# A change to a kernel

A Trainium2 kernel in Tile. Each change is traced through the code before it is run; then its result is given, and at the end why.

## The inputs

From the reference program:

~~~python
D_MODEL = 1024
BATCH = 1
SEQ = 1024
DEPTH = 1
CHUNK = 64
LEFT_CHUNKS = 8
BAND = (LEFT_CHUNKS + 1) * CHUNK
HEAD_DIM = 64
A_HEADS = 8
A_WIDTH = A_HEADS * HEAD_DIM
REL_CLIP = 256
B_HEADS = 4
B_QK_WIDTH = B_HEADS * 2 * HEAD_DIM
B_V_WIDTH = B_HEADS * 2 * HEAD_DIM
ROPE_THETA = 500000.0
ROT_DIM = HEAD_DIM // 4
D_FF = 2816
Q_BLOCK = 128
EPS = 1e-6
NEG = -1e30
IN_SIZES = (A_WIDTH, A_WIDTH, A_WIDTH, B_QK_WIDTH, B_QK_WIDTH, B_V_WIDTH, D_MODEL, D_MODEL)
IN_WIDTH = sum(IN_SIZES)
IN_SPLITS = np.cumsum(IN_SIZES)[:-1].tolist()
kernel_name = 'hybrid_chunk_diff_macaron'
_first_inputs = setup_inputs
_narrow_inputs = setup_inputs
~~~

The reference program's inputs, by name, type and shape:

~~~text
x: float32 [1, 1024, 1024]
g_ffn1: float32 [1, 1024]
w_ffn1_gu: float32 [1, 1024, 5632]
w_ffn1_down: float32 [1, 2816, 1024]
g_mix: float32 [1, 1024]
w_in: float32 [1, 1024, 5120]
qn_a: float32 [1, 64]
kn_a: float32 [1, 64]
rel_bias: float32 [1, 513, 8]
qn_b: float32 [1, 64]
kn_b: float32 [1, 64]
lambda_q1: float32 [1, 64]
lambda_k1: float32 [1, 64]
lambda_q2: float32 [1, 64]
lambda_k2: float32 [1, 64]
g_subln: float32 [1, 128]
w_up_a: float32 [1, 512, 1024]
w_up_b: float32 [1, 512, 1024]
w_out: float32 [1, 1024, 1024]
g_ffn2: float32 [1, 1024]
w_ffn2_gu: float32 [1, 1024, 5632]
w_ffn2_down: float32 [1, 2816, 1024]
g_final: float32 [1, 1024]
~~~

## The kernel

This version passes the check below. Parts that the changes do not touch are left out, as marked.

~~~python
import heapq
import math
from collections import deque
from contextlib import ExitStack
import numpy as np
import concourse.bass as bass
import concourse.tile as tile
from concourse import mybir
from concourse.masks import make_identity
from concourse._compat import with_exitstack
F32 = mybir.dt.float32
F32R = mybir.dt.float32r
# ... lines 13 to 17 left out
P = 128
S = 1024
D = 1024
NT = S // P
NK = D // P
# ... lines 23 to 25 left out
CHUNK = 64
NEG = -1e30
EPS = 1e-6
# ... lines 29 to 31 left out
WIN = 5
NW = 6
ORDER_A = "F F S0 V F T00 T01 F S1 F T10 T11 F"
ORDER_B = "S0 T0 T1 S1 F F F V E F F F F"
SPACE = 3000
HSTART, HSPACE = 5500, 2500
SUMS, LASTWAIT, LATE = 5000, 4000, 1500
# ... lines 39 to 45 stand in the diff
    def __init__(self, lag, steps):
        self.lag, self.steps = lag, list(steps)
        self.arm()
    def arm(self):
        if self.steps:
            self.lag.later(self.steps[0][0], self.step)
# ... lines 52 to 58 left out
class Lag:
    def __init__(self, nc):
        self.nc, self.now, self.queue, self.busy, self.n = nc, 0.0, [], False, 0
        self.users, self.rings = {}, {}
    def matmul(self, ps, lhs, rhs, **flags):
        self.nc.tensor.matmul(ps, lhs, rhs, **flags)
        self.now += max(rhs.shape[-1], 256) / 2.4
        self.poll()
    def transpose(self, ps, x, ident):
        self.nc.tensor.transpose(ps, x, ident)
        self.now += x.shape[-1] / 1.2
    def later(self, ns, fn):
        self.n += 1
        heapq.heappush(self.queue, (self.now + ns, self.n, fn))
    def chain(self, keys, *steps):
        chain = Chain(self, steps)
        for key in keys:
            self.users.setdefault(key if isinstance(key, tuple) else id(key), []).append(chain)
    def settle(self, *keys):
        for key in keys:
            for chain in self.users.pop(key if isinstance(key, tuple) else id(key), []):
                chain.finish()
    def tile(self, pool, shape, dtype, tag, bufs):
        ring = self.rings.setdefault((id(pool), tag), [])
        if len(ring) == bufs:
            self.settle(ring.pop(0))
        t = pool.tile(shape, dtype, name=tag, tag=tag, bufs=bufs)
        ring.append(t)
        return t
    def poll(self, all=False):
# ... lines 89 to 91 left out
        while self.queue and (all or self.queue[0][0] <= self.now):
            heapq.heappop(self.queue)[2]()
        self.busy = False
class Weights:
    def __init__(self, nc, pool, pe):
        self.nc, self.pool, self.pe = nc, pool, pe
        self.srcs, self.items, self.marks = [], [], {}
        self.raw, self.rooms, self.parts, self.n_done, self.at = [], [], [], 0, 0.0
# ... lines 100 to 102 left out
        self.others, self.returned = set(), None
# ... lines 104 to 108 left out
    def add(self, src, split):
# ... lines 110 to 113 left out
    def load(self, n=1):
        while n and self.places and len(self.raw) < len(self.srcs):
            place = self.places.popleft()
            if place in self.lent and len(self.raw) >= self.limit:
                self.give_back(place)
                continue
            if place in self.others and len(self.raw) >= self.others_limit:
                self.others.remove(place)
                self.returned(place[1])
                continue
            src, split = self.srcs[len(self.raw)]
            pool, tag = place if place in self.others else (self.pool, place)
# ... lines 126 to 128 left out
            self.rooms.append(place)
            n -= 1
    def more(self, pool, tags, limit, returned):
        places = [(pool, tag) for tag in tags]
        self.others.update(places)
# ... lines 134 to 136 left out
    def give_back(self, place):
        slot = self.lent.pop(place)
        if slot not in self.lent.values():
            self.free.append(slot)
            self.pe.later(0, self.next)
    def split(self, lo_engine=None):
# ... lines 143 to 148 left out
        slot = self.free.popleft()
        wh = self.pool.tile([P, 1024], F32R, name="wh", tag=f"wh{slot}")
        wl = self.pool.tile([P, 1024], F32R, name="wl", tag=f"wl{slot}")
        ws, at = [], 0
# ... lines 153 to 156 left out
        def high():
            for w, h, l in ws:
                self.nc.scalar.copy(h, w)
        def low():
            for w, h, l in ws:
                (lo_engine or self.nc.vector).tensor_tensor(l, w, h.bitcast(F32), op=ALU.subtract)
            for r in frees:
                self.places.append(self.rooms[r])
# ... lines 165 to 170 left out
    def get(self, i):
        while len(self.parts) <= i:
            self.next()
        wh, wl, chain, _ = self.parts[i]
        chain.finish()
        return wh, wl
    def done(self, n=1):
        for _ in range(n):
            self.free.append(self.parts[self.n_done][3])
            self.n_done += 1
            self.at = max(self.at + SPACE, self.pe.now)
            self.pe.later(self.at - self.pe.now, self.next)
    def next(self):
        n, limit = self.marks.get(len(self.parts), (0, 0))
        if n and self.free:
            self.marks[len(self.parts)] = (n - 1, limit)
            slot, self.limit = self.free.popleft(), limit
            for part in "hl":
# ... lines 189 to 191 left out
        elif self.free:
            self.split()
@with_exitstack
def kernel_body(ctx, tc, io, out):
    nc = tc.nc
    cp = ctx.enter_context(tc.tile_pool(name="cp", bufs=1))
    wp = ctx.enter_context(tc.tile_pool(name="wp", bufs=1))
    xp = ctx.enter_context(tc.tile_pool(name="xp", bufs=1))
    dp = ctx.enter_context(tc.tile_pool(name="dp", bufs=1, space=DRAM))
    fl = ctx.enter_context(tc.tile_pool(name="fl", bufs=1, space=PSUM))
    ctx.enter_context(tc.manual_schedule())
    pe = Lag(nc)
    ident = cp.tile([P, P], F32, name="ident")
    mhalf = cp.tile([P, 8], F32, name="mhalf")
    nc.vector.memset(mhalf, -0.5)
    warm = cp.tile([P, 1], F32, name="warm")
# ... lines 208 to 213 stand in the diff
    g_d = dp.tile([NT, P, 2, D], F32, name="g_d")
    o_d = {n: dp.tile([P, 2, 4, S], F32, name="o" + n + "_d") for n in "ab"}
    rope_d = dp.tile([P, 4 * NT * ROT], F32, name="rope_d")
    EW = 768
    ER = 32
    band_d = dp.tile([8, EW], F32, name="band_d")
    e_d = dp.tile([8, ER, EW], F32, name="e_d")
    h_d = dp.tile([PLAIN, P, S], F32, name="h_d")
    hq_d = dp.tile([7 * sum(GROUPS), P, 512], F32, name="hq_d")
    x2_d = dp.tile([S, D], F32, name="x2_d")
# ... lines 224 to 229 left out
        for tag, (cols, bufs) in tags.items():
# ... lines 231 to 238 left out
    def pairs():
        f = PLAIN
# ... lines 241 to 244 left out
    pools, paired_end = {}, {}
    def ffn_weights(w_gu, w_down):
        def block(o):
            return w_gu[:, o : o + P].rearrange("(k p) f -> p k f", p=P), NK
        def differences(j, g, u):
            (g0, g1), (u0, u1) = [(w[:, :512], w[:, 512:]) for w in (weights.raw[g], weights.raw[u])]
            t = pools["ffn"].tile([P, 1024], F32, name="tw", tag=f"x{4 + j}")
            if j == 0:
                nc.gpsimd.tensor_tensor(t[:, :512], u0, g0, op=ALU.subtract)
                nc.gpsimd.tensor_tensor(t[:, 512:], u1, t[:, :512], op=ALU.subtract)
            else:
                nc.gpsimd.tensor_tensor(t[:, :512], u1, u0, op=ALU.subtract)
                nc.gpsimd.tensor_tensor(t[:, 512:], g1, pools["t2"], op=ALU.subtract)
            pools["t2"] = t[:, 512:]
            return t
        def down_operand(p, top, bottom, ts, i):
            def piece():
                (b11, b12), (b21, b22) = [(w[:, :512], w[:, 512:]) for w in (weights.raw[top], weights.raw[bottom or top])]
                engine = nc.gpsimd
                if p == 5:
                    ts[i] = pools["T"][:, i] if i < 4 else pe.tile(pools["ffn"], [P, 512], F32, "sg", 3)
                    engine.tensor_tensor(ts[i], b12, b11, op=ALU.subtract)
                elif p == 6:
                    engine.tensor_tensor(ts[i], b22, ts[i], op=ALU.subtract)
                elif p == 4:
                    engine.tensor_tensor(ts[i], b21, ts[i], op=ALU.subtract)
                elif p == 3:
                    engine.tensor_tensor(b12, b22, b12, op=ALU.subtract)
                return {1: b11, 2: b21, 3: b22, 7: b12}.get(p, ts.get(i))
            if p == 1:
                return lambda: weights.raw[top][:, :512], top, [], 0
            return piece, top if p == 5 else bottom, {3: [bottom], 7: [top]}.get(p, []), p in (3, 4, 5, 6)
        first = len(weights.items)
        for f in range(NF):
            if f < PLAIN:
                weights.add(*block(f * P))
                weights.add(*block(FF + f * P))
            else:
                g, u = weights.source(*block(f * P)), weights.source(*block(FF + f * P))
                weights.item(lambda g=g: [weights.raw[g]], g, [], 0)
                for j in range(2):
# ... lines 286 to 290 left out
        for tops, bottoms in pairs():
            top, bottom = [[weights.source(*row(f)) for f in fs] for fs in (tops, bottoms)]
            ts = {}
            for p in PRODUCTS:
                for i in range(len(tops)):
                    operands.append(down_operand(p, top[i], bottom[i], ts, i))
        paired_end[first] = len(weights.srcs)
        for i in range(0, len(operands), 2):
# ... lines 299 to 301 left out
            weights.item(
                lambda both=both: [piece() for piece, _, _, _ in both],
                max(needs for _, needs, _, _ in both),
                [r for _, _, frees, _ in both for r in frees],
                2 * max(made for _, _, _, made in both),
            )
        for f in range(PLAIN):
            weights.add(*row(f))
        return first
    def column_group(w, col):
        src = w[:, col : col + 512].rearrange("(q k p) f -> q p k f", p=P, k=2)
        first = len(weights.items)
        for q in range(src.shape[0]):
            weights.add(src[q], 2)
        return first
# ... lines 317 to 322 left out
    def mm3(ps, terms, start=True, stop=True):
# ... lines 324 to 331 left out
    def new_xT(half):
        for part in "hl":
# ... lines 334 to 338 left out
    def transpose_into_xT(y, t, k0, bank="t"):
        c = (t % 4) * P
        ps = banks[bank]()
        for k in range(4):
            pe.transpose(ps[:, k * P : (k + 1) * P], y[:, k * P : (k + 1) * P], ident)
        ps3 = ps.rearrange("p (a b) -> p a b", a=4)
        hi = xT["h", t // 4, k0 // 4][:, :, c : c + P]
        lo = xT["l", t // 4, k0 // 4][:, :, c : c + P]
        pe.chain(
            (ps, ("xT", t)),
            (150, lambda: nc.scalar.copy(hi, ps3)),
            (1300, lambda: nc.vector.tensor_tensor(lo, ps3, hi.bitcast(F32), op=ALU.subtract)),
        )
        return ps
    def rstd_of(pool, ss, n, width, tag):
        r = pool.tile([P, width], F32, name=tag, tag=tag, bufs=4)
        nc.gpsimd.tensor_scalar(r, ss, 1.0 / n, EPS, op0=ALU.mult, op1=ALU.add)
        nc.gpsimd.tensor_tensor(r, r, mhalf[:, :width], op=ALU.pow)
        return r
    def gain_row(pool, name, queue=nc.gpsimd):
        g = pool.tile([P, D], F32, name="gain", tag="gain", bufs=1)
        queue.dma_start(g, io[name].partition_broadcast(P))
        return g
    class Norm:
        def __init__(self, pool, x_t, g, place=None):
            self.pool, self.x, self.g, self.y, self.place, self.scaled = pool, x_t, g, None, place, False
        def stats(self):
            if self.y is None:
                pe.settle(self.x)
                self.y = self.place if self.place is not None else pe.tile(self.pool, [P, D], F32, "xn", 2)
                ss = self.pool.tile([P, 1], F32, name="ss", tag="ss", bufs=4)
                nc.scalar.activation(self.y, self.x, AF.Square, accum_out=ss)
                self.r = rstd_of(self.pool, ss, D, 1, "rs")
        def scale(self):
            self.stats()
            if not self.scaled:
                self.scaled = True
                nc.vector.scalar_tensor_tensor(self.y, self.x, self.r, self.g, op0=ALU.mult, op1=ALU.mult)
        def into_xT(self, t, sums=None):
            self.scale()
            ps = [
                transpose_into_xT(self.y[:, kk * 512 : (kk + 1) * 512], t, 4 * kk, "fill" if sums and t % 2 else "t")
                for kk in range(2)
            ]
            if sums:
                sums(t, *ps)
    def ffn(pool, base, x_d, begin, when, after, gain, beside):
# ... lines 386 to 388 left out
        def product(ps, w, col, moving, start=True, stop=True):
            wh, wl = weights.get(w)
# ... lines 391 to 394 left out
        def plain():
            n_half = 0
            for half in range(2):
                if half == 0:
                    place_sums()
                for f in range(PLAIN):
                    spans = [(0, 256), (256, 512)] if half == f == 0 and len(when) > 4 else [(0, 512)]
                    for c0, c1 in spans:
# ... lines 403 to 414 left out
                        def store(f=f, o=half * 512 + c0, n=c1 - c0, h=h):
                            nc.sync.dma_start(h_d[f, :, o : o + n], h)
# ... lines 417 to 427 left out
                ts = [pool.tile([P, 2, 512], F32R, name="S", tag=tag) for tag in tag.split()]
# ... lines 429 to 459 left out
            ts = [pool.tile([P, 2, 512], F32, name="S", tag=tag) for tag in ("x6", "x7")]
# ... lines 461 to 469 left out
        def last_sum():
            s4 = sums_of["S4"]
            parts = [xt_tile(part, 1, 0) for part in "hl"]
            sums_of[4] = [(parts[0][:, k, :], parts[1][:, k, :]) for k in range(4)]
            for k in range(4):
                def high(k=k):
                    nc.scalar.copy(sums_of[4][k][0], s4[k])
                def low(k=k):
                    h, l = sums_of[4][k]
                    nc.vector.tensor_tensor(l, s4[k], h.bitcast(F32), op=ALU.subtract)
                pe.chain((("S4",),), (5000 + 1200 * k, high), (3470, low))
        def block(f):
# ... lines 482 to 484 left out
            pe.settle(("one in use", f - 1))
            one = pool.tile([P, D], F32, name="gain", tag="gain", bufs=1)[:, :512]
            p1 = bank()
            product(p1, g, 0, quarter(0, 0))
            pe.chain((p1, ("one", f)), (150, lambda: nc.scalar.copy(one, p1)))
            m = f - PLAIN
            h = hs[f] = pe.tile(pool, [P, S], F32, "x6", 1) if m % 3 == 2 else pe.tile(pool, [P, S], F32, "xn", 2)
# ... lines 492 to 495 left out
            def add2():
                pe.settle(("one", f))
                nc.vector.tensor_tensor(h0, p2, one, op=ALU.add)
# ... lines 499 to 502 left out
            def add6():
                pe.settle(("one", f))
                nc.vector.tensor_tensor(a, p6, one, op=ALU.add)
            pe.chain((p6, ("a", f), ("one in use", f), a), (150, add6))
            b = pe.tile(pool, [P, 512], F32, "sg", 3)
            if f == NF - 1:
                hidden.rooms.extend(("e0", "e1", "e2"))
                hidden.load()
                for i in range(3):
                    pe.later(HSTART + 2600 * i, hidden.next)
# ... lines 513 to 515 left out
            if f == NF - 1:
                weights.more(pool, ["e3", "e4", "e5", "e6", "e7"], paired_end[base], hidden.returned)
            def add5():
                pe.settle(("a", f))
                nc.vector.tensor_tensor(b, p5, a, op=ALU.add)
# ... lines 521 to 524 left out
            def add7():
                pe.settle(("b", f))
                nc.vector.tensor_tensor(a, p7, a, op=ALU.add)
                nc.vector.tensor_tensor(c, p5, a, op=ALU.add)
# ... lines 529 to 532 left out
            def add4():
                pe.settle(("c", f))
                nc.vector.tensor_tensor(a, p4, a, op=ALU.add)
            pe.chain((p4, a, ("h", f)), (150, add4), (795, lambda: nc.scalar.activation(h1, a, AF.Silu)))
            p3 = bank()
            pe.settle(("S4",))
            product(p3, u, 512, sums_of[4])
            weights.done()
            def add3():
                nc.vector.tensor_tensor(b, p3, b, op=ALU.add)
            def times0():
                pe.settle(("h", f))
                nc.vector.scalar_tensor_tensor(h0, h0, 0.5, b, op0=ALU.mult, op1=ALU.mult)
                nc.vector.scalar_tensor_tensor(h1, h1, 0.5, c, op0=ALU.mult, op1=ALU.mult)
            def store():
                if m % 2 == 0:
                    nc.sync.dma_start(hidden.place(m // 2, 1), h0)
                    return
                top = hs[f - 1]
                a11, a21, a12, a22 = top[:, :512], top[:, 512:], h0, h1
                for p, a in ((2, a12), (4, a22)):
                    nc.sync.dma_start(hidden.place(m // 2, p), a)
                def sums():
                    nc.gpsimd.tensor_tensor(a22, a21, a22, op=ALU.add)
                    nc.gpsimd.tensor_tensor(a21, a11, a21, op=ALU.subtract)
                    nc.gpsimd.tensor_tensor(a11, a22, a11, op=ALU.subtract)
                    nc.gpsimd.tensor_tensor(a12, a12, a11, op=ALU.subtract)
                def put():
                    for p, a in ((5, a22), (7, a21), (6, a11), (3, a12)):
                        nc.sync.dma_start(hidden.place(m // 2, p), a)
                pe.chain((("pair", m // 2), top, h), (SUMS, sums), (6500, put))
            pe.chain((p3, b, c, h, ("stored", f)), (150, add3), (600, times0), (1300, store))
        x, acc = {}, {}
        class Hidden:
            def __init__(self):
                self.n = 7 * sum(GROUPS)
                self.raw, self.rooms, self.parts, self.at, self.n_done, self.n_last = [], deque(), [], 0.0, 0, 0
                self.operands = [(sum(GROUPS[:n]) + i, p) for n, g in enumerate(GROUPS) for p in PRODUCTS for i in range(g)]
                self.at_operand = {op: j for j, op in enumerate(self.operands)}
            def place(self, pair, p):
                return hq_d[self.at_operand[pair, p]]
            def returned(self, tag):
                self.rooms.append(tag)
                self.load()
            def load(self):
                while self.rooms and 2 * len(self.raw) < self.n:
                    j, tag = 2 * len(self.raw), self.rooms.popleft()
                    for pair, _ in self.operands[j : j + 2]:
                        pe.settle(("stored", PLAIN + 2 * pair), ("stored", PLAIN + 2 * pair + 1), ("pair", pair))
                    raw = pool.tile([P, 2, 512], F32, name="raw", tag=tag)
                    nc.sync.dma_start(raw, hq_d[j : j + 2].rearrange("j p c -> p j c"))
                    self.raw.append((raw, tag))
                if 2 * len(self.raw) == self.n:
                    self.load_last()
            def load_last(self):
# ... lines 588 to 602 stand in the diff
                    return
                for part in self.parts[-4:]:
                    part[1].finish()
                t = xt_tile("hl"[m % 2], 0, m % 4 // 2, shape=(P, 2, 2, 512))
                raw, tag = self.raw[m]
                def high():
                    nc.scalar.copy(t[:, 0], raw)
                def low():
                    nc.vector.tensor_tensor(t[:, 1], raw, t[:, 0].bitcast(F32), op=ALU.subtract)
                    self.rooms.append(tag)
                    self.load()
                self.parts.append((t, Chain(pe, [(0, high), (1100, low)])))
            def get(self, j):
                while len(self.parts) <= j // 2:
                    self.next()
                t, chain = self.parts[j // 2]
                chain.finish()
                return t[:, 0, j % 2], t[:, 1, j % 2]
            def done(self):
# ... lines 622 to 628 stand in the diff
            return raw
        def residual(c):
            raw = pe.tile(pool, [P, D], F32, "xn", 2)[:, :512]
            nc.sync.dma_start(raw, x_d[c * P : (c + 1) * P, :512])
            pe.chain(
                (raw, x[c]),
                (4000, lambda: nc.gpsimd.tensor_tensor(x[c][:, :512], x[c][:, :512], raw, op=ALU.add)),
            )
        def quarter_sums(n, p, c, ps):
            first, end = n == 0, n == len(GROUPS) - 1
            c11, c12 = x[c][:, :512], x[c][:, 512:]
            c21, c22 = x[4 + c][:, :512], x[4 + c][:, 512:]
            u2, a5, a7 = [acc[i][:, c] for i in (2, 5, 7)]
            def plus(to, what, by=None, engine=nc.vector):
                return lambda: engine.tensor_tensor(to, by if by is not None else to, what, op=ALU.add)
# ... lines 644 to 652 stand in the diff
                to = a5 if p == 5 else a7
                now = [copy(to, ps) if first else plus(to, ps)]
            else:
                now = [plus(c21 if p == 4 else c12, ps)]
            pe.settle(("acc", c))
            pe.chain((ps, x[c], x[4 + c], ("acc", c)), *zip((300, 0), now))
            if end and p == 5:
                pe.chain((x[4 + c], ("acc", c)), (900, plus(c22, a5, engine=nc.gpsimd)))
# ... lines 661 to 671 stand in the diff
            for t in range(NT):
                x[t] = pool.tile([P, D], F32, name="x", tag=f"x{t}")
            for i, place in ((2, ("h", 1, 1)), (5, ("l", 1, 1)), (7, ("h", 1, 0))):
                acc[i] = xp.tile([P, 4, 512], F32, name="acc", tag="xT%s%d%d" % place)
            pools["T"] = xp.tile([P, 4, 512], F32, name="T", tag="xTl10")
            pe.later(HSPACE, hidden.next)
            n_product = 0
            for n, g in enumerate(GROUPS):
                for p in PRODUCTS:
# ... lines 681 to 683 left out
                    for i in range(g):
                        (hh, hl), (wh, wl) = hidden.get(j), weights.get(first + j // 2)
                        ws = slice(j % 2 * 512, (j % 2 + 1) * 512)
                        for c in range(4):
                            cs = slice(c * P, (c + 1) * P)
                            mm3(ps[c], [(hh[:, cs], hl[:, cs], wh[:, ws], wl[:, ws])], start=i == 0, stop=i == g - 1)
                        j += 1
                        if j % 2 == 0 or j == hidden.n:
                            hidden.done()
                            weights.done()
                    for c in range(4):
                        quarter_sums(n, p, c, ps[c])
                    if n == 0 and p in (2, 5):
# ... lines 697 to 705 stand in the diff
            first = nth
            for t in range(NT):
                ts = slice(t * P, (t + 1) * P)
                for c in range(2):
                    cs = slice(c * 512, (c + 1) * 512)
                    ps = banks["mm"]()
                    for i, f in enumerate(fs):
                        pe.settle(("hl", f))
                        hh, hl = last[f]
                        wh, wl = weights.get(first + i)
                        mm3(ps, [(hh[:, ts], hl[:, ts], wh[:, cs], wl[:, cs])], start=i == 0, stop=i == len(fs) - 1)
                        if t == NT - 1 and c == 1:
                            weights.done()
# ... lines 719 to 727 stand in the diff
        plain()
        nth += 2 * PLAIN
        last_sum()
        for f in range(PLAIN, NF):
            if f >= 6 and beside:
                beside.pop(0)()
            block(f)
        paired()
        down(range(PLAIN), after)
    ph1 = ExitStack()
    fp = ph1.enter_context(tc.tile_pool(name="fp1", bufs=1, reuse_waits="tile"))
    pools["ffn"] = fp
    psum_stage("pp1", mm=(512, 4), t=(512, 2))
    x = [fp.tile([P, D], F32, name="x", tag=f"x{t}") for t in range(NT)]
    def load_x(t):
        nc.sync.dma_start(x[t], io["x"][0, t * P : (t + 1) * P, :])
    nc.scalar.activation(warm, mhalf[:, 0:1], AF.Silu)
    load_x(0)
    g1 = gain_row(fp, "g_ffn1", nc.sync)
# ... lines 747 to 752 left out
    for t in range(4, NT):
# ... lines 754 to 756 left out
    early = [fp.tile([P, D], F32, name="early", tag=f"e{t}") for t in range(4)]
    norms = [Norm(fp, x[t], g1, early[t] if t < 4 else None) for t in range(NT)]
    norms[0].stats()
    norms[1].stats()
    norms[0].scale()
    norms[1].scale()
    norms[0].into_xT(0)
    pe.poll(all=True)
    norms[2].stats()
    weights.split(nc.gpsimd)
    norms[1].into_xT(1)
    pe.poll(all=True)
    norms[2].scale()
    norms[3].stats()
    weights.split()
    new_xT(1)
    rest = list(range(2, NT))
    def begin1(sums):
        t = rest.pop(0)
        norms[t].into_xT(t, sums if t >= 4 else None)
        if t == 3:
            while len(weights.parts) < 2 * PLAIN:
                weights.split()
            for i in range(2 * PLAIN, NW):
                pe.later(3000 * i, weights.next)
        if t + 1 < NT:
            pe.later(0, norms[t + 1].scale)
        if t + 2 < NT:
            pe.later(600, norms[t + 2].stats)
    gm = []
    def after1(t, xt):
        if t == 0:
# ... lines 789 to 800 stand in the diff
            at = [0]
            def columns(n):
                at[0] += n
                return room[:, at[0] - n : at[0]]
            return columns
        def load_rows(self):
# ... lines 807 to 810 left out
            columns = self.place()
# ... lines 812 to 819 left out
        def make_rows(self):
            for j in range(2):
                nc.gpsimd.memset(cg[j * HD : j * HD + ROT, 2:4], 1.0)
            for i, factor in ((0, 1.0 / math.sqrt(HD)), (2, 1.0 / math.sqrt(HD)), (4, 1.0 - LAMBDA_INIT)):
                nc.gpsimd.tensor_scalar(cg[:, i : i + 1], cg[:, i : i + 1], factor, 1.0, op0=ALU.mult, op1=ALU.mult)
# ... lines 825 to 828 left out
            for i, (a, b) in enumerate(self.lam):
                nc.vector.tensor_tensor(a, a, b, op=ALU.mult)
                nc.vector.reduce_sum(lam[:, i : i + 1], a, axis=AX.X)
            nc.scalar.activation(lam, lam, AF.Exp)
            nc.vector.tensor_tensor(nlam, lam[:, 1:2], lam[:, 0:1], op=ALU.subtract)
            nc.vector.tensor_scalar(nlam, nlam, -LAMBDA_INIT, None, op0=ALU.add)
        def load_rope(self):
            nc.sync.dma_start(e_d, band_d.unsqueeze(1).to_broadcast([8, ER, EW]))
            columns = self.place()
            self.cs = columns(2 * NT * HALF).rearrange("p (c t e) -> p c t e", c=2, t=NT)
# ... lines 839 to 843 left out
            self.rope = columns(4 * NT * ROT)
        def make_rope(self):
            tables = self.rope.rearrange("p (n c t e) -> p n c t e", n=2, c=2, t=NT)
            for n in range(2):
                ct, st = tables[:, n, 0], tables[:, n, 1]
                for j in range(2):
                    own = self.gr[n][:, j * HALF : (j + 1) * HALF].unsqueeze(1).to_broadcast([P, NT, HALF])
                    other = self.gr[n][:, (1 - j) * HALF : (2 - j) * HALF].unsqueeze(1).to_broadcast([P, NT, HALF])
                    js = slice(j * HALF, (j + 1) * HALF)
                    nc.vector.tensor_tensor(ct[:, :, js], self.cs[:, 0], own, op=ALU.mult)
                    nc.vector.tensor_tensor(st[:, :, js], self.cs[:, 1], other, op=ALU.mult)
                nc.vector.tensor_scalar(st[:, :, :HALF], st[:, :, :HALF], -1.0, None, op0=ALU.mult)
            nc.sync.dma_start(rope_d, self.rope)
    beside = Beside()
    ffn(fp, base_ffn1, io["x"][0], begin1, WHEN1, after1, lambda: gm.append(gain_row(fp, "g_mix", nc.sync)), [beside.load_rows, beside.make_rows, beside.load_rope, beside.make_rope])
    gains = {n: cg[:, i : i + 1] for i, n in enumerate(("qa", "ka", "qb", "kb"))}
    gsub = cg[:, 4:5]
    held = []
    def project_all(cols, evac):
        for col in cols:
# ... lines 864 to 869 stand in the diff
                    mm3(ps, [(xs("h", k, t), xs("l", k, t), wh[:, cs], wl[:, cs])], start=k == 0, stop=k == NK - 1)
                    if t == NT - 1 and k % 2 == 1:
                        weights.done()
                    if k == NK - 1:
                        evac(col, t, ps)
                    yield
    def evac_group(col, t, ps):
        if "ap" not in pools:
# ... lines 878 to 883 left out
    def steps(n):
        for _ in range(n):
            next(filler, None)
    steps(8)
    pe.poll(all=True)
    ph1.close()
    ph2 = ExitStack()
    ap = pools["ap"] = ph2.enter_context(tc.tile_pool(name="ap", bufs=1, reuse_waits="tile"))
    rope_t = ap.tile([P, 4 * NT * ROT], F32, name="rope_t")
    nc.sync.dma_start(rope_t, rope_d)
    rope_t = rope_t.rearrange("p (n c t e) -> p n c t e", n=2, c=2, t=NT)
    rope = {n: (rope_t[:, i, 0], rope_t[:, i, 1]) for i, n in enumerate(("qb", "kb"))}
    def qk_evac(n, t, ps):
        rot = n in rope
        qn = pe.tile(ap, [P, 512], F32, "qn", 2)
        q3 = qn.rearrange("p (h d) -> p h d", d=HD)
# ... lines 900 to 910 stand in the diff
            )
        def rotate():
            ct, st = rope[n]
            a = ap.tile([P, 8, ROT], F32, name="ra", tag="ra", bufs=1)
            b = ap.tile([P, 8, ROT], F32, name="rb", tag="rb", bufs=1)
            for j in range(2):
                nc.gpsimd.tensor_tensor(
# ... lines 918 to 920 left out
                    op=ALU.mult,
                )
            nc.gpsimd.tensor_tensor(a, q3[:, :, :ROT], ct[:, t : t + 1, :].to_broadcast([P, 8, ROT]), op=ALU.mult)
            nc.gpsimd.tensor_tensor(q3[:, :, :ROT], a, b, op=ALU.add)
        def transposed():
            pt = banks["t"]()
            for u in range(4):
                pe.transpose(pt[:, u * P : (u + 1) * P], qn[:, u * P : (u + 1) * P], ident)
            stg = pe.tile(ap, [P, 2, 512], F32R, "stg", 2)
            def high():
                nc.scalar.activation(stg[:, 0], pt, AF.Copy, scale=gains[n])
            def low():
                nc.vector.scalar_tensor_tensor(
                    stg[:, 1], pt, gains[n], stg[:, 0].bitcast(F32), op0=ALU.mult, op1=ALU.subtract
                )
            def store():
                for part in range(2):
                    nc.sync.dma_start(
                        qk_d[n][:, part, :, t * P : (t + 1) * P],
                        stg[:, part].bitcast(F32).rearrange("p (u s) -> p u s", u=4),
                    )
            pe.chain((pt, stg, qn), (128, high), (901, low), (800, store))
        turn = [(775, rotate), (4320, transposed)] if rot else [(600, transposed)]
        pe.chain((ps, qn), (579, square), (814, reduce), (750, root), (2591, normed), *turn)
    def v_evac(n, t, ps):
        heads = 8 if n == "va" else 4
        stg = pe.tile(ap, [P, 1024], F32R, "stg", 2)
        sv = stg.rearrange("p (h c d) -> p h c d", h=heads, c=2)
# ... lines 949 to 956 stand in the diff
        pool, tag, bufs = pools["gate"]
        gs = pe.tile(pool, [P, 512], F32, tag, bufs)
# ... lines 959 to 965 stand in the diff
    def load_keys(a, u, j, half):
        k = ap.tile([P, 512], F32R, name="uk", tag="uk", bufs=6)
        for r in range(2):
            nc.sync.dma_start(
                k[r * HD : (r + 1) * HD, :].bitcast(F32),
                qk_d["k" + a][j * HD : (j + 1) * HD, r, u, half * 512 : (half + 1) * 512],
# ... lines 972 to 991 left out
    def transposed_parts(p, n, hi, lo, keys):
# ... lines 993 to 996 left out
        pe.chain(
            (pt, *keys),
            (250, lambda: nc.scalar.copy(hi, pt3)),
            (184 + 120 * n, lambda: nc.vector.tensor_tensor(lo, pt3, hi.bitcast(F32), op=ALU.subtract)),
        )
    class PairA:
# ... lines 1003 to 1015 left out
        def load_v(cls, h):
            if h in cls.v or h >= 8:
                return
            v = cls.v[h] = ap.tile([P, NT, P], F32R, name="uv", tag="uv", bufs=3)
# ... lines 1020 to 1035 left out
        def score(self, i):
            sp = pools["sp"]
# ... lines 1038 to 1050 left out
            def biased():
                nc.vector.tensor_tensor_reduce(
                    out=p, in0=ps[:, k0 * P : (b + 1) * P], in1=bias[:, (WIN - nk) * P :], scale=-1.0, scalar=3e38,
                    op0=ALU.add, op1=ALU.min, accum_out=m[:, 0:1],
                )
            def exp():
                nc.scalar.activation(p, p, AF.Exp, bias=m[:, 0:1], scale=-1.0, accum_out=m[:, 1:2])
            def scale():
                nc.vector.reciprocal(m[:, 2:3], m[:, 1:2])
                nc.gpsimd.tensor_scalar(p, p, m[:, 2:3], 1.0, op0=ALU.mult, op1=ALU.mult)
            pe.chain((ps, whole), (0, biased), (568 + 140 * nk, exp), (680 + 120 * nk, scale))
        def transpose(self, i, part):
            if i == 0 and part == 0:
                sp = pools["sp"]
# ... lines 1065 to 1067 left out
            pe.settle(whole)
# ... lines 1069 to 1072 left out
        def values(self):
            h, b = self.h, self.b
            v = self.v[h]
            pe.settle(self.ph)
# ... lines 1077 to 1080 left out
            for kb in range(self.k0, b + 2):
                at = [i for i, (_, k0, nk, _) in enumerate(self.p) if k0 <= kb < k0 + nk]
# ... lines 1083 to 1108 left out
    class ItemB:
# ... lines 1110 to 1181 left out
        def values(self):
# ... lines 1183 to 1190 left out
            on = self.on = sp_tile([P, P], "on", 2)
            sq = sp_tile([P, P], "sqo", 1)
            ss = sp_tile([P, 1], "sso", 4)
            box = {}
# ... lines 1195 to 1267 left out
    pe.poll(all=True)
    def load_bias(h):
# ... lines 1270 to 1276 left out
        last = WIN * P - CHUNK
# ... lines 1278 to 1282 left out
    with tc.tile_pool(name="sa", bufs=1, reuse_waits="tile") as sp:
# ... lines 1284 to 1287 left out
        pe.poll(all=True)
        psum_stage("pp3", s=(1024, 1), t=(512, 3), o=(512, 1))
        run_a([PairA(h, b) for h in range(8) for b in range(0, NT, 2)])
        pe.poll(all=True)
    with tc.tile_pool(name="sb", bufs=1, reuse_waits="tile") as sp:
# ... lines 1293 to 1295 left out
        pe.poll(all=True)
    ph2.close()
    fp = ctx.enter_context(tc.tile_pool(name="fp3", bufs=1, reuse_waits="tile"))
    pools["ffn"] = fp
    psum_stage("pp5", mm=(512, 4), t=(512, 2))
    pools["gate"] = (fp, "sg", 3)
    oT = {}
    for t in range(NT):
        oT["a", t] = fp.tile([P, 2, 4, P], F32R, name="oa", tag=f"x{t}")
        oT["b", t] = fp.tile([P, 2, 4, P], F32R, name="ob", tag=f"e{t}")
# ... lines 1306 to 1311 left out
    def load_gates(c, t):
        if c < 2 and (c, t) not in gates:
            if (c, t) == (0, 2):
                gates[c, t] = fp.tile([P, 2, 512], F32, name="gain", tag="gain", bufs=1)
            else:
                gates[c, t] = pe.tile(fp, [P, 2, 512], F32, "xn", 2)
# ... lines 1318 to 1323 left out
    for _ in filler:
# ... lines 1325 to 1327 left out
    for t in range(4, NT):
# ... lines 1329 to 1332 left out
    def product(n, c, t):
        ps = up[n, c, t] = bank()
        o = oT[n, t]
        first = base_up + 4 * c + (0 if n == "a" else 2)
        for k in range(4):
            (wh, wl), cs = weights.get(first + k // 2), slice((k % 2) * 512, (k % 2 + 1) * 512)
            mm3(ps, [(o[:, 0, k, :], o[:, 1, k, :], wh[:, cs], wl[:, cs])], start=k == 0, stop=k == 3)
            if t == NT - 1 and k % 2 == 1:
                weights.done()
        if c == 1 and n == "a":
            x[t] = fp.tile([P, D], F32, name="x", tag=f"x{t}")
# ... lines 1344 to 1347 left out
    for c in range(2):
        for t in range(AHEAD):
            product("a", c, t)
        for t in range(NT):
            if t + AHEAD < NT:
# ... lines 1353 to 1356 left out
            y = pe.tile(fp, [P, 512], F32, "sg", 3)
            def gate(i, n, c=c, t=t, gt=gt):
                nc.vector.tensor_tensor(gt[:, i], up[n, c, t], gt[:, i], op=ALU.mult)
            def both(y=y, gt=gt, c=c, t=t):
                pe.settle(up["a", c, t], up["b", c, t])
                nc.vector.tensor_tensor(y, gt[:, 0], gt[:, 1], op=ALU.add)
                if (c, t) != (0, 2):
                    first = t + 3 if c == 0 and t < 2 else t + 2
                    load_gates(c + first // NT, first % NT)
                else:
                    g2.append(gain_row(fp, "g_ffn2"))
# ... lines 1368 to 1377 left out
    for c in range(2):
        cs = slice(c * 512, (c + 1) * 512)
        for t in range(NT):
            if c == 1 and t == NT - 1:
                norms[3].into_xT(3)
            ps = bank()
            pe.settle(("yT", t), ("xT", t))
            o = (t % 4) * P
            for k in range(NK):
                (wh, wl), ks = weights.get(base_out + 4 * c + k // 2), slice((k % 2) * 512, (k % 2 + 1) * 512)
                yh, yl = [yT[part, t // 4, k // 4][:, k % 4, o : o + P] for part in "hl"]
                mm3(ps, [(yh, yl, wh[:, ks], wl[:, ks])], start=k == 0, stop=k == NK - 1)
                if t == NT - 1 and k % 2 == 1:
                    weights.done()
            def add(t=t, cs=cs, ps=ps):
                nc.vector.tensor_tensor(x[t][:, cs], x[t][:, cs], ps, op=ALU.add)
            def store(t=t):
                nc.sync.dma_start(x2_d[t * P : (t + 1) * P, :], x[t])
            pe.chain((ps, x[t]), (150, add), *([(650, store)] if c == 1 else []))
            if c == 1:
                norms[t] = Norm(fp, x[t], g2[0])
                if 4 <= t < NT - 1:
                    if t == 4:
                        new_xT(0)
                    norms[t - 4].into_xT(t - 4)
                if t >= 2:
                    pe.chain((), (300, norms[t - 2].stats), (2000, norms[t - 2].scale))
    new_xT(1)
    rest2 = list(range(4, NT))
    def begin2(sums):
        t = rest2.pop(0)
        norms[t].into_xT(t, sums)
        if t + 2 < NT:
            pe.chain((), (300, norms[t + 2].stats), (2000, norms[t + 2].scale))
# ... lines 1412 to 1420 stand in the diff
    "x": (1, S, D), "g_ffn1": (1, D), "w_ffn1_gu": (1, D, 2 * FF), "w_ffn1_down": (1, FF, D), "g_mix": (1, D),
    "w_in": (1, D, 5120), "qn_a": (1, HD), "kn_a": (1, HD), "qn_b": (1, HD), "kn_b": (1, HD),
    "lambda_q1": (1, HD), "lambda_k1": (1, HD), "lambda_q2": (1, HD), "lambda_k2": (1, HD),
    "g_subln": (1, 2 * HD), "w_up_a": (1, 512, D), "w_up_b": (1, 512, D), "w_out": (1, D, D),
    "g_ffn2": (1, D), "w_ffn2_gu": (1, D, 2 * FF), "w_ffn2_down": (1, FF, D), "g_final": (1, D),
}
def _rope_table():
    pos = np.arange(S, dtype=np.float32)
# ... lines 1429 to 1431 left out
def kernel(**inputs):
# ... lines 1433 to 1436 left out
    def add(name, a):
        arrays[f"in_{name}"] = a
        io[name] = nc.dram_tensor(f"in_{name}", a.shape, F32, kind="ExternalInput").ap()
    for name in _SHAPES:
        add(name, np.ascontiguousarray(inputs[name]))
    add("rel_rev", np.ascontiguousarray(np.asarray(inputs["rel_bias"])[0, ::-1, :].T))
    add("rope", _rope_table())
    out = nc.dram_tensor("out_dram", (S, D), F32, kind="ExternalOutput").ap()
# ... lines 1445 to 1447 left out
    return np.asarray(r.results[0]["out_dram"]).reshape(1, S, D)
~~~

## The check

Each version is built for the chip and then run in the instruction-level simulator with its race detector on. The run must end, and the outputs must be finite and agree with the reference within bounds. A version can fail by a data race, a semaphore race, a deadlock, NaN or inf, wrong values, a read of memory that it has not written, or a refusal by the build. The simulator fills memory that was never written with NaN and refuses most reads of bytes that still belong to an earlier tile. Tile gives a tile its slot at its first write; tiles of one tag take their slots in the order in which the code first writes them, while other ready work may be reordered; a deadlock over slots is found when the kernel is built.

## Change 1, to the kernel above

~~~diff
--- before.py
+++ after.py
@@ -39,7 +39,7 @@
 PLAIN = 2
 GROUPS = (5, 5)
 assert PLAIN + 2 * sum(GROUPS) == NF
-PRODUCTS = (1, 2, 5, 6, 4, 3, 7)
+PRODUCTS = (1, 2, 5, 6, 7, 4, 3)
 WHEN1 = (0, 2, 3, 7, 9, 11)
 WHEN2 = (0, 1, 5, 7)
 class Chain:
@@ -208,6 +208,8 @@
     cg = cp.tile([P, 5], F32, name="cg")
     lam = cp.tile([P, 2], F32, name="lam")
     nlam = cp.tile([P, 1], F32, name="nlam")
+    ss_x1 = cp.tile([P, NT], F32, name="ss_x1")
+    r_x1 = cp.tile([P, NT], F32, name="r_x1")
     x1_d = dp.tile([S, D], F32, name="x1_d")
     qk_d = {n: dp.tile([P, 2, 4, S], F32, name=n + "_d") for n in ("qa", "ka", "qb", "kb")}
     v_d = {n: dp.tile([NT, P, 1024], F32, name=n + "_d") for n in ("va", "vb")}
@@ -588,15 +590,17 @@
                 while len(self.rooms) >= 2 and self.n_last < PLAIN:
                     f = self.n_last
                     raw = last_raw(f)
-                    h, l = last[f] = [
-                        pool.tile([P, S], F32R, name="hl", tag=self.rooms.popleft()) for _ in range(2)
-                    ]
+                    tags = [self.rooms.popleft() for _ in range(2)]
+                    used.update(tags)
+                    h, l = last[f] = [pool.tile([P, S], F32R, name="hl", tag=tag) for tag in tags]
                     pe.chain(
                         (("hl", f), raw),
                         (LASTWAIT, lambda h=h, raw=raw: nc.scalar.copy(h, raw)),
                         (1100, lambda h=h, l=l, raw=raw: nc.vector.tensor_tensor(l, raw, h.bitcast(F32), op=ALU.subtract)),
                     )
                     self.n_last += 1
+                    if self.n_last == PLAIN:
+                        pools["spare"] = [f"e{i}" for i in range(8) if f"e{i}" not in used]
             def next(self):
                 m = len(self.parts)
                 if 2 * m >= self.n or m >= self.n_done + 4:
@@ -622,7 +626,7 @@
                 self.n_done += 1
                 self.at = max(self.at + HSPACE, pe.now)
                 pe.later(self.at - pe.now, self.next)
-        hidden, last, hs = Hidden(), {}, {}
+        hidden, last, hs, used = Hidden(), {}, {}, set()
         def last_raw(f):
             raw = pe.tile(pool, [P, S], F32, "xn", 2)
             nc.sync.dma_start(raw, h_d[f])
@@ -644,9 +648,9 @@
             def copy(to, what):
                 return lambda: nc.scalar.copy(to, what)
             if p == 1:
-                now = [copy(u2, ps)] if first else [plus(c11, ps), plus(u2, ps)]
+                now = [copy(u2, ps), copy(c11, ps)] if first else [plus(u2, ps), plus(c11, ps)]
             elif p == 2:
-                now = [plus(c11, ps, u2) if first else plus(c11, ps)]
+                now = [plus(c11, ps)]
             elif p == 6:
                 now = [plus(u2, ps)]
             elif p in (5, 7):
@@ -661,11 +665,13 @@
             elif end and p == 6:
                 pe.chain(
                     (x[c], ("acc", c)), (900, plus(a5, u2, engine=nc.gpsimd)),
-                    (LATE, plus(c12, a5, engine=nc.gpsimd)), (LATE, plus(a7, u2, engine=nc.gpsimd)),
+                    (LATE, plus(c12, a5, engine=nc.gpsimd)),
                 )
             elif end and p == 7:
-                later[c] = (x[4 + c], ("acc", c)), (0, plus(c21, a7, engine=nc.gpsimd)), (LATE, plus(c22, a7, engine=nc.gpsimd))
-        later = {}
+                pe.chain(
+                    (x[4 + c], ("acc", c)), (900, plus(a7, u2, engine=nc.gpsimd)),
+                    (LATE, plus(c21, a7, engine=nc.gpsimd)), (LATE, plus(c22, a7, engine=nc.gpsimd)),
+                )
         def paired():
             nonlocal nth
             first, j = nth, 0
@@ -697,9 +703,9 @@
                         for t in range(4, NT) if p == 2 else range(4):
                             cols = slice(0 if t >= 4 else 512, D)
                             nc.sync.dma_start(x[t][:, cols], x_d[t * P : (t + 1) * P, cols])
-                    if n == 0 and p in (4, 3, 7) or (n, p) == (1, 1):
-                        residual((4, 3, 7, 1).index(p))
-                    if (n, p) == (1, 3):
+                    if n == 0 and p in (6, 7, 4, 3):
+                        residual((6, 7, 4, 3).index(p))
+                    if (n, p) == (1, 4):
                         gain()
             nth = first + -(-j // 2)
         def down(fs, done):
@@ -719,9 +725,7 @@
                     def add(ps=ps, t=t, cs=cs):
                         nc.vector.tensor_tensor(x[t][:, cs], ps, x[t][:, cs], op=ALU.add)
                     pe.chain((ps, x[t]), (610, add))
-                if t < 4:
-                    pe.chain(*later[t])
-                elif t == 4:
+                if t == 0:
                     for c in range(4):
                         pe.settle(("acc", c))
                 done(t, x[t])
@@ -789,12 +793,22 @@
             new_xT(0)
         elif t == 4:
             new_xT(1)
-        norm = Norm(fp, xt, gm[0])
-        def store():
+        box = {}
+        def spare(n):
+            return fp.tile([P, D], F32, name="xn", tag=pools["spare"][n])
+        def gained():
             pe.settle(xt)
             nc.sync.dma_start(x1_d[t * P : (t + 1) * P, :], xt)
-            norm.stats()
-        pe.chain((), (1000, store), (1300, norm.scale), (1600, lambda: norm.into_xT(t)))
+            box["y"] = spare(t % 3)
+            nc.gpsimd.tensor_tensor(box["y"], xt, gm[0], op=ALU.mult)
+            nc.scalar.activation(spare(3), xt, AF.Square, accum_out=ss_x1[:, t : t + 1])
+            if t == NT - 1:
+                nc.gpsimd.tensor_scalar(r_x1, ss_x1, 1.0 / D, EPS, op0=ALU.mult, op1=ALU.add)
+                nc.gpsimd.tensor_tensor(r_x1, r_x1, mhalf, op=ALU.pow)
+        def into_xT():
+            for kk in range(2):
+                transpose_into_xT(box["y"][:, kk * 512 : (kk + 1) * 512], t, 4 * kk)
+        pe.chain((("into", t),), (1000, gained), (4300, into_xT))
     class Beside:
         def place(self):
             room = fp.tile([P, D], F32, name="room", tag="x7")
@@ -864,6 +878,7 @@
             first = base_in + 4 * (col // 512)
             for t in range(NT):
                 ps = banks["fill"]() if "fill2" not in banks or t % 2 == 0 else banks["fill2"]()
+                pe.settle(("into", t))
                 pe.settle(("xT", t))
                 for k in range(NK):
                     (wh, wl), cs = weights.get(first + k // 2), slice((k % 2) * 512, (k % 2 + 1) * 512)
@@ -900,11 +915,12 @@
         ss = ap.tile([P, 8], F32, name="ss8", tag="ss8", bufs=3)
         box = {}
         def square():
-            nc.scalar.square(qn, ps)
+            nc.scalar.activation(qn, ps, AF.Square, scale=r_x1[:, t : t + 1])
         def reduce():
             nc.vector.reduce_sum(ss, q3, axis=AX.X)
         def root():
             box["r"] = rstd_of(ap, ss, HD, 8, "rs8")
+            nc.gpsimd.tensor_scalar(box["r"], box["r"], r_x1[:, t : t + 1], 1.0, op0=ALU.mult, op1=ALU.mult)
         def normed():
             nc.vector.tensor_tensor(
                 q3, ps.rearrange("p (h d) -> p h d", d=HD), box["r"].unsqueeze(2).to_broadcast([P, 8, HD]), op=ALU.mult
@@ -949,8 +965,10 @@
         ps3 = ps.rearrange("p (h d) -> p h d", h=heads)
         pe.chain(
             (ps, stg),
-            (95, lambda: nc.scalar.copy(sv[:, :, 0], ps3)),
-            (600, lambda: nc.vector.tensor_tensor(sv[:, :, 1], ps3, sv[:, :, 0].bitcast(F32), op=ALU.subtract)),
+            (95, lambda: nc.scalar.activation(sv[:, :, 0], ps3, AF.Copy, scale=r_x1[:, t : t + 1])),
+            (600, lambda: nc.vector.scalar_tensor_tensor(
+                sv[:, :, 1], ps3, r_x1[:, t : t + 1], sv[:, :, 0].bitcast(F32), op0=ALU.mult, op1=ALU.subtract
+            )),
             (1390, lambda: nc.sync.dma_start(v_d[n][t], stg.bitcast(F32))),
         )
     def g_evac(n, t, ps):
@@ -959,7 +977,7 @@
         i, c = int(n[1]), int(n[2])
         pe.chain(
             (ps, gs),
-            (150, lambda: nc.scalar.copy(gs, ps)),
+            (150, lambda: nc.scalar.activation(gs, ps, AF.Copy, scale=r_x1[:, t : t + 1])),
             (700, lambda: nc.sync.dma_start(g_d[t, :, i, c * 512 : (c + 1) * 512], gs)),
         )
     pools["gate"] = (ap, "qn", 2)
@@ -1412,9 +1430,12 @@
     gf = []
     def after2(t, xt):
         norm = Norm(fp, xt, gf[0])
+        def stats():
+            norm.place = fp.tile([P, D], F32, name="xn", tag=pools["spare"][t % 4])
+            norm.stats()
         def store():
             nc.sync.dma_start(out[t * P : (t + 1) * P, :], norm.y)
-        pe.chain((), (1000, norm.stats), (2000, norm.scale), (1300, store))
+        pe.chain((), (1000, stats), (2600, norm.scale), (1300, store))
     ffn(fp, base_ffn2, x2_d, begin2, WHEN2, after2, lambda: gf.append(gain_row(fp, "g_final", nc.sync)), [])
     pe.poll(all=True)
 _SHAPES = {
~~~

### Trace

1. The diff, in order.
- `PRODUCTS`: order 1,2,5,6,7,4,3; affects `down_operand`, `Hidden.operands`, `paired`.
- New `cp` tiles `ss_x1`, `r_x1`, each [128, 8] fp32.
- `load_last`: records the tags taken in `used`; at `n_last == PLAIN` sets `pools["spare"]` to the `e` tags not in `used`.
- `used = set()` per `ffn` call.
- `quarter_sums`: first group copies `ps` into `u2` and `c11`; `a7 += u2` moves to p = 7; `later` removed.
- `paired`: `residual` at p = 6,7,4,3 of group 0; `gain()` at (1,4).
- `down`: all four `("acc", c)` settled at t = 0.
- `after1`: `Norm` replaced by `y = xt*gm` in `spare(t % 3)`, Square into `spare(3)` and `ss_x1[:, t]`; `r_x1` written at t = 7; chain key `("into", t)`.
- `project_all`: settles `("into", t)`.
- `qk_evac`, `v_evac`, `g_evac`: read `r_x1[:, t]`.
- `after2`: `norm.place` from `spare[t % 4]`.

2. Do the weight operands survive the reorder? Per i: p=5 writes `ts = b12-b11`, p=6 `ts = b22-ts`, p=7 returns `b12` of `top` and frees `top`, p=4 `ts = b21-ts`, p=3 takes both halves from `bottom`. `top` is used only by p = 1, 5, 7, so 7 is still its last use. With 5 operands per product and items of two, each list stays in product order. The operand values are unchanged.

3. Are the hidden operands placed correctly? `place(pair, p)` indexes `at_operand`, built from `PRODUCTS`, and `load` reads `hq_d[j : j + 2]` in the same order. Writers and readers move together.

4. Do the four quarters sum as before? Pk is the product summed over both groups.
- c11: copy P1, add P2, residual, then group 1 P1, P2: x + P1 + P2. `residual(0)` comes at p = 6, after the copy at p = 1.
- u2 = P1 + P6 once group 1 p = 6 is done. `a5 += u2`, then `c12 += a5`; with p = 3, c12 = x + P5 + P1 + P6 + P3.
- p = 7 at the end: `a7 += u2`, then c21 and c22 gain a7. c22 took a5 at p = 5, before `a5 += u2`. c21 gains P4 at p = 4.
- Order: each `quarter_sums` runs `pe.settle(("acc", c))` first, so the p = 6 chain is issued before p = 7 reads `u2`, and the p = 7 chain before p = 4 adds into `c21`.
- ScalarE reads `ps` twice; one engine, one bank. The algebra closes.

5. `residual` now runs earlier. It uses `xn` with 2 bufs through `pe.tile`, which settles the chains keyed by the tile it replaces; `raw` is a slice of that tile, so the residual's own chain is not among them. Residual 2 is created two products after residual 0, and residual 3 two products after residual 1; one product is at least 5 × 4 matmuls of 213 ns, so the add due after 4000 ns has been issued by then. Each slot's readers are issued before its reuse.

6. `down`: `add` at t is chained under `x[t]`, and the chains from `quarter_sums` may be issued before or after it. All are additions into `x[t]`, which commute. `gained` begins with `pe.settle(xt)`, so every pending add is issued before the store and Square.

7. Does `spare` have four entries? `load_last` takes 2 tags for each of PLAIN = 2 rows: 4 tags. The list has 8 − (e tags used) ≥ 4 entries, so indices 0..3 exist. `down` reads `last[f]` for f = 0, 1 before `done`, so the list is set. Whether the spare raws are fully read rests partly on lines left out (134 to 136); `next` and `get` finish each part chain.

8. Who writes `r_x1` first? Only `gained` at `t == NT - 1`. `down` calls `done(7, x[7])` as the last act of `ffn`, after the last matmul of t = 7. Call `pe.now` at that point T. `pe.chain` arms `later(1000, gained)`, due at T + 1000, key `("into", 7)`. No poll follows inside `ffn`.

9. What runs next? `steps(8)` calls `next(filler)` 8 times. `project_all` yields once per k and NK = 8, so the 8 steps cover the first column group, t = 0, k = 0..7. `pe.settle(("into", 0))` finishes chain 0 only, long since done. Each `mm3` issues `pe.matmul` calls with N = 512, each adding 512/2.4 ≈ 213 ns and calling `poll`. The body of `mm3` is left out; the hi/lo terms mean at least one matmul per k, and the name and four operands point to three.

10. Does the clock pass T + 1000 before the first evac? `evac` is called at k = 7. At one matmul per k that is 8 × 213 = 1704 ns; at three, 5120 ns. Either way `poll` fires `gained` for t = 7 by the fifth matmul. So the `r_x1` writes are issued before `evac(col, 0, ps)` even creates its chain. `evac_group` also holds evacs while `"ap" not in pools` (its body is left out), and `pe.poll(all=True)` precedes `ph1.close()`. The suspected unwritten read closes: every reader follows the write in program order, and Tile tracks that dependency.

11. Is `ss_x1` full by then? Chains t = 0..6 were armed earlier with the same 1000 ns delay, so the heap issues them before t = 7. All 8 columns are written. `mhalf` is [128, 8], matching NT = 8.

12. Slot reuse in `spare(t % 3)`. y(t) is read by `into_xT` at T_t + 5300; y(t+3) is written at T_{t+3} + 1000. One t of `down` issues 2 × 2 `mm3` calls. At three matmuls that is 2560 ns per t, 7680 ns for three, and 8680 > 5300. At the tail, y(7) uses spare 1, last read by `into_xT(4)` at T_4 + 5300, before T_7 + 1000. `spare(3)` has no reader, so each new write only follows the previous one. `into_xT(7)` at about T + 5300 is issued at the latest by the poll before `ph1.close()`. The margin depends on the unseen count in `mm3`.

13. `new_xT` reuses the tags holding `acc`. `new_xT(0)` at t = 0 takes the half-0 tags; `acc` lives in `xTh11`, `xTl11`, `xTh10`, taken at t = 4, after the settle at t = 0. The acc readers are issued first.

14. The scaling. With q = r·ps: Square with scale r gives q², `rs8` = rstd(q), times r, times `ps` gives q·rstd. V: hi = r·ps, lo = ps·r − hi. Gates: r·ps. PSUM partitions are the tokens of tile t, as in `r_x1[:, t]`.

15. Operand legality. `Copy` with a pointer scale matches `scale=gains[n]` in `transposed`. GpSimd touches only SBUF: `xt`, `gm[0]`, `box["r"]`. In `v_evac`, `scalar_tensor_tensor` has one PSUM input, as the Trainium skill's "PSUM — Partial Sum Buffer" requires. Its operands are 3-D: `ps3` ([128, 8, 64] for `va`, [128, 4, 128] for `vb`) and strided `sv[:, :, 1]`, where the printed use in `low` is 2-D; the Trainium skill does not give a dimension limit for this form, and partition plus two free dims is a small pattern.

16. `after2`: `stats` sets `place` before `norm.stats()`. y(t) is stored at T_t + 4900; slot reuse at T_{t+4} + 1000, about 11240 ns later than T_t. The store is issued first.

17. Weighing. No fault is certain from the printed lines. The riskiest new access is the read of `r_x1`, closed by `self.poll()` in `Lag.matmul` firing `gained` for t = 7 before k = 7. Remaining risks are a slot deadlock on the `e` tags through unseen lines and a refusal of the 3-D `scalar_tensor_tensor`. The version is expected to pass.

Verdict before the run: it passes the check (chance of passing: 66 in 100).

### Result

The version deadlocked.

~~~text
DeadlockException: Deadlock detected!
Tile w32_3917 (needed by I-3918, InstDMACopy from kernel.py::127) is waiting for a slot of tag 'w322' of pool 'wp' (bufs=1); all of that tag's slots are held by w32_3243.
If the tiles on a line above must be live at the same time, raise bufs= for their tag or give some of them another tag.
  line 1466, in kernel: with tile.TileContext(nc) as tc:
~~~

## Trying a fix

The message says that the load of `w32_3917` waits for slot `w322` of pool `wp`, held by `w32_3243`. In `down_operand`, `p == 3` runs `engine.tensor_tensor(b12, b22, b12, op=ALU.subtract)`: it reads and overwrites the right half of `raw[top]`. Product 7 only returns that `b12`, and its item frees `top`. The new `PRODUCTS` puts 7 before 3. So 7 takes the raw `b12`, its room goes back to `places`, a new load may claim it, and the later piece of 3 still touches the old tile. The old tile cannot be released before an instruction behind the load. Step 2 wrongly takes 3 to use `bottom` alone. This repair forms `b22 - b12` at 7, the first of the two and the owner of `top`'s release, and counts that operation there. Then 3 reads only `b22`, and `frees` stays right.

~~~diff
--- before.py
+++ after.py
@@ -271,10 +271,10 @@
                 elif p == 4:
                     engine.tensor_tensor(ts[i], b21, ts[i], op=ALU.subtract)
-                elif p == 3:
+                elif p == 7:
                     engine.tensor_tensor(b12, b22, b12, op=ALU.subtract)
                 return {1: b11, 2: b21, 3: b22, 7: b12}.get(p, ts.get(i))
             if p == 1:
                 return lambda: weights.raw[top][:, :512], top, [], 0
-            return piece, top if p == 5 else bottom, {3: [bottom], 7: [top]}.get(p, []), p in (3, 4, 5, 6)
+            return piece, top if p == 5 else bottom, {3: [bottom], 7: [top]}.get(p, []), p in (4, 5, 6, 7)
         first = len(weights.items)
         for f in range(NF):
~~~

Product 7 now forms its operand while both raws are held, then frees `top`; product 3 reads `b22` and frees `bottom`. No piece touches a raw after its room is returned, and the values match those of the old order. Tops now return before products 4 and 3, so the loads of the next group and the return of the `e` tags shift. A second fault in the spare tiles or in `r_x1` could have been hidden, so some risk remains. Chance of passing: 72 in 100.

The patched version passed the check.

The run confirms that the build now orders every instruction and that the outputs agree with the reference; the patched version was not run on a chip. The patch cures the fault: each `top` is freed after its last use, and product 7 again gets `b22 - b12`. It gives up nothing of the change and adds no ordering. The two changed lines ran only together, so the new `made` set is not proven by itself.

## Why change 1 failed

The rule is that a raw may be freed no earlier than at the last product that touches it, and that an operand formed in place must be formed no later than in the product that returns it, before it is returned. The first part follows from bufs=1 on the raw's tag together with the written order that `tc.manual_schedule()` fixes on every engine: the load into a freed room waits for every use of the old tile, one issued after that load included, and meanwhile holds up everything written after it on its engine. Before the change, product 3 ran ahead of product 7, and that order alone protected both the free and the value.

On a chip. The build stops while the instructions are being ordered, so no program exists and nothing reaches a chip.

The trace in hindsight. Step 2 went wrong: "p=3 takes both halves from `bottom`", "`top` is used only by p = 1, 5, 7, so 7 is still its last use" and "The operand values are unchanged." The unpacking puts `b12` in `weights.raw[top]`, and the `p == 3` branch writes it in place, so `top` is used by p = 1, 5, 3 and 7. All three claims are false.

Step 4's "The algebra closes" assumed that P7 kept its operand, which it did not. Step 17 placed the slot risk on the `e` tags through unseen lines; the message names a tag of `wp`, and the deciding lines were printed, so its "No fault is certain from the printed lines" is false as well.

To carry over. When the order of products or stages is permuted, list for each stage every buffer it reads, overwrites in place and frees, side effects included. Then check in the new order that each in-place producer precedes its consumer and that each free comes no earlier than the buffer's last use.
